# A change to a kernel

A Trainium2 kernel in Tile. Each change is traced through the code before it is run; then its result is given, and at the end why.

## The inputs

From the reference program:

~~~python
D_MODEL = 1024
BATCH = 1
SEQ = 512
DEPTH = 1
D_FF = 2816
D_PLE = 256
D_GMLP = D_MODEL
N_SGU_GROUPS = 4
CHUNK = 128
D_POOL = D_MODEL
POOL_WINDOWS = (2, 4, 8, 16)
N_POOL_GROUPS = len(POOL_WINDOWS)
D_IN = 2 * D_GMLP + D_POOL + 2 * D_MODEL
EPS = 1e-6
PLE_DIM = 256
D_MIX = D_MODEL
HEAD_DIM = 64
RMS_EPS = 1e-6
CONV_W = D_MIX // 4
CONV_K = 3
NSA_HEADS = 6
NSA_KV_HEADS = 2
NSA_GROUP = NSA_HEADS // NSA_KV_HEADS
NSA_W = NSA_HEADS * HEAD_DIM
NSA_KV_W = NSA_KV_HEADS * HEAD_DIM
CMP_BLOCK = 32
CMP_STRIDE = 16
SLC_BLOCK = 64
SLC_TOPK = 16
WIN = 512
Q_BLOCK = 128
FORCE_SCORE = 1e4
DIL_PAIRS = ((128, 1), (512, 4), (2048, 16))
DIL_HEADS_PER_PAIR = 2
DIL_HEADS = DIL_HEADS_PER_PAIR * len(DIL_PAIRS)
DIL_W = DIL_HEADS * HEAD_DIM
DIL_BLOCK = 128
IN_SIZES = ((CONV_W,) * 4
            + (NSA_W,) + (NSA_KV_W,) * 6
            + (NSA_HEADS * 3, NSA_W)
            + (DIL_W,) * 4)
D_IN_2 = sum(IN_SIZES)
_drawn_inputs = setup_inputs
def setup_inputs(seed=0):
    out = dict(first_inputs(seed))
    for name, value in second_inputs(seed + 1).items():
        if name != "x":
            out[name + "_2"] = value
    return out
def setup_inputs(seed=0):
    import zlib
    import numpy as np
    out = dict(_drawn_inputs(seed))
    spreads = {}
    factors = {'ffn1_pre_g': 4.346,
     'ffn1_post_g': 6.114,
     'mix_pre_g': 3.965,
     'sgu_norm_g': 23.774,
     'sgu_b': 8.0,
     'pool_scale': 6.094,
     'mix_post_g': 4.649,
     'ffn2_pre_g': 7.28,
     'ffn2_post_g': 8.0,
     'ple_pre_g': 8.0,
     'ple_post_g': 5.193,
     'norm_mix_2': 3.697,
     'conv_b_2': 34.098,
     'cmp_pe_2': 3.257,
     'p_2': 4.297,
     'w_ple_gate_2': 6.116,
     'w_ple_proj_2': 4.275}
    for name, (base, spread) in spreads.items():
        noise = np.random.default_rng([zlib.crc32(name.encode()), seed]).standard_normal(out[name].shape)
        drawn = base * np.exp(spread * noise) if base else spread * noise
        out[name] = __import__('jax').numpy.asarray(drawn.astype(out[name].dtype))
    for name, factor in factors.items():
        out[name] = (out[name] * factor).astype(out[name].dtype)
    return out
~~~

## The kernel

This version passes the check below. Parts that the changes do not touch are left out, as marked.

~~~python
import contextlib
from contextlib import ExitStack
import concourse.bass as bass
import concourse.tile as tile
from concourse import mybir
from concourse.masks import make_identity
from concourse._compat import with_exitstack
F32 = mybir.dt.float32
F32R = mybir.dt.float32r
I32 = mybir.dt.int32
AF = mybir.ActivationFunctionType
OP = mybir.AluOpType
AX = mybir.AxisListType
P = 128
T = 512
D = 1024
DK = D // P
# ... lines 18 to 20 left out
NEG = -1e30
HALVES = ((0, 256), (256, 512))
ALL = ((0, 512),)
G_FFN1_PRE, G_FFN1_POST, G_MIX_PRE, G_SGU, G_POOL, G_MIX_POST = 0, 8, 16, 24, 32, 40
G_FFN2_PRE, G_FFN2_POST, G_PLE_PRE, G_PLE_POST, G_MIX2 = 48, 56, 64, 72, 80
G_CONVW, G_CONVB = 88, 94
C_AB, C_AC, C_AH, C_AZ = 0, 256, 512, 768
C_NQ, C_KC, C_VC, C_KS, C_VS, C_KW, C_VW, C_G = 1024, 1408, 1536, 1664, 1792, 1920, 2048, 2176
C_NZ, C_DQ, C_DK, C_DV, C_DZ = 2194, 2578, 2962, 3346, 3730
class Weights:
    def __init__(self, nc, pool, ahead, bufs, raw_bufs, act):
        self.nc, self.pool, self.ahead, self.bufs, self.raw_bufs = nc, pool, ahead, bufs, raw_bufs
        self.act = act
        self.plan, self.ready, self.made, self.used = [], {}, 0, 0
        self.raws, self.specs = {}, []
    def add(self, pieces, nk, ncols, units):
        r = len(self.specs)
        self.specs.append((pieces, nk, ncols))
        for u in units or [None]:
            self.plan.append((r, u))
    def block(self, w, r0, nk, c0, ncols, split=128, act=False):
        src = w[r0:r0 + nk * P, c0:c0 + ncols].rearrange("(k p) c -> p k c", p=P)
# ... lines 43 to 47 left out
            t = self.pool.tile([P, 2048], F32, tag="raw", name=f"raw{r}", bufs=self.raw_bufs)
# ... lines 49 to 53 left out
    def split(self, hi, lo, src):
        self.nc.scalar.activation(hi, src, AF.Copy)
        self.nc.vector.tensor_tensor(lo, src, hi.bitcast(F32), op=OP.subtract)
    def split_act(self, src):
        nk, w = src.shape[1], src.shape[2]
# ... lines 59 to 66 left out
    def _make(self):
# ... lines 68 to 75 left out
        k0, k1, c0, c1 = u
        nk, w = k1 - k0, c1 - c0
# ... lines 78 to 80 left out
        lo = lo[:, :nk * w].rearrange("p (k c) -> p k c", c=w)
        self.split(hi, lo, v[:, k0:k1, c0:c1])
        self.ready[n] = [(hi[:, k, :], lo[:, k, :]) for k in range(nk)]
# ... lines 84 to 91 stand in the diff
        self.ensure(1)
# ... lines 93 to 103 stand in the diff
    tp = ctx.enter_context(tc.tile_pool(name="tmps", bufs=5))
    sp = ctx.enter_context(tc.tile_pool(name="smalls", bufs=12))
    wp = ctx.enter_context(tc.tile_pool(name="weights", bufs=1))
    pp = ctx.enter_context(tc.tile_pool(name="psum", bufs=8, space=bass.MemoryType.PSUM))
# ... lines 108 to 111 left out
    def act(dt=F32):
        return ap_.tile([P, T], dt, tag="a", name=nm("a"))
    def tmp(dt=F32):
        return tp.tile([P, T], dt, tag="t", name=nm("t"))
    def small(n, dt=F32):
        w = 16 if n <= 16 else 96
        return sp.tile([P, w], dt, tag=f"s{w}", name=nm("s"), bufs=24 if w == 16 else 4)[:, :n]
    def psum():
        return pp.tile([P, 512], F32, tag="ps", name=nm("ps"))
    W = Weights(nc, wp, 3, 4, 2, act)
# ... lines 122 to 128 left out
    w2in = a["w_in_2"]
    def w2(c0, n, **kw):
        W.block(w2in, 0, 8, c0, n, **kw)
# ... lines 132 to 137 left out
        src = a["w_in"][:, D + 256 * c:D + 256 * c + 256].rearrange("(k p) c -> p k c", p=P)
# ... lines 139 to 150 left out
    cols(a["w_o"], 0, D)
    add_ffn("ffn2_w_gate", "ffn2_w_up", "ffn2_w_down", 0)
# ... lines 153 to 160 stand in the diff
        W.add([(0, rows[:, C_DV:C_DV + 384].rearrange("(k p) c -> p k c", p=P))],
# ... lines 162 to 181 stand in the diff
    for c in (0, 512):
        for k0 in (0, 4):
            rows = a["w_ple_gate_2"][k0 * P:(k0 + 4) * P, c:c + 512]
# ... lines 185 to 191 left out
        t = wp.tile([P, 2048], F32, tag="raw", name=f"x{c}", bufs=2)
# ... lines 193 to 200 left out
    ident = cp.tile([P, P], F32, name="ident")
# ... lines 202 to 206 left out
    grow = tmp()[0:96, :P]
# ... lines 208 to 217 left out
    G = cp.tile([P, 96], F32, name="gains")
# ... lines 219 to 222 left out
        nc.scalar.activation(hi, src, AF.Copy, scale=gc)
        nc.vector.scalar_tensor_tensor(lo, src, gc, hi.bitcast(F32), op0=OP.mult, op1=OP.subtract)
    split = lambda src, hi, lo: W.split(hi, lo, src)
    def pair():
        return act(F32R), act(F32R)
    def power(col):
        nc.gpsimd.tensor_tensor(col, col, mhalf[:, :col.shape[1]], op=OP.pow)
    def col_to_row(col):
        ps = psum()
        for i in range(col.shape[1]):
            nc.tensor.transpose(ps[:, i * P:(i + 1) * P], col[:, i:i + 1].to_broadcast([P, P]), ident)
        return ps[:, :col.shape[1] * P]
    def mm_k(ps, parts, v, first, last, c0=0, t0=0, t1=T):
        (hi, lo), (xh, xl) = parts, v
        for j, (w, m) in enumerate(((hi, xh), (hi, xl), (lo, xh))):
            nc.tensor.matmul(ps[:, :t1 - t0], w[:, c0:c0 + P], m[:, t0:t1],
                             start=first and j == 0, stop=last and j == 2)
    def mm(ps, unit, xs, k0, first, last, c0=0, t0=0, t1=T):
        nk = len(unit)
        for k in range(nk):
            mm_k(ps, unit[k], xs[k0 + k], first and k == 0, last and k == nk - 1, c0, t0, t1)
    def mm_tok(ps, unit, xs, k0, i, first, last):
        nk = len(unit)
        for k in range(nk):
            (hi, lo), (xh, xl) = unit[k], xs[k0 + k]
            for j, (w, v) in enumerate(((hi, xh), (hi, xl), (lo, xh))):
                nc.tensor.matmul(ps[:, :w.shape[1]], v[:, i * P:(i + 1) * P], w,
                                 start=first and k == 0 and j == 0,
                                 stop=last and k == nk - 1 and j == 2)
    def unit_mm(xs):
# ... lines 253 to 258 stand in the diff
            self.row = act()
            self.seen = set()
            self.col = [None] * 4
        def add(self, src, hf, eng):
# ... lines 263 to 281 left out
        def to_row(self, hf):
            t0, t1 = HALVES[hf]
            nc.scalar.activation(self.row[:, t0:t1], col_to_row(self.c), AF.Copy)
    class State:
        pass
    S = State()
    pg = psum()
    nc.tensor.transpose(pg[:, :8], g0row, ident[:8, :8])
    nc.vector.tensor_copy(G0, pg[:, :8])
    xs = [pair() for _ in range(DK)]
    units0 = [[], []]
    S.open = [psum() for _ in range(4)]
    def open_k(k, units, pss, xs, t0=0, t1=T, hf=0):
        for u in range(4):
            mm_k(pss[u][:, t0:t1], units[u // 2][k], xs[k], k == 0, k == DK - 1, (u % 2) * P, t0, t1)
    for k in range(DK):
        ps = psum()
# ... lines 299 to 303 left out
        if k % 2 == 0:
            for j in range(2):
                units0[j] += W.split_act(raw0[j][k // 2])
        if k >= 2:
# ... lines 308 to 319 stand in the diff
    for c in range(2):
# ... lines 321 to 338 stand in the diff
            hk = h[k][:, t0:t1]
            (nc.gpsimd if k % 2 else nc.vector).tensor_tensor(u, f[k][:, t0:t1], fnorm.row[:, t0:t1],
                                                              op=OP.mult)
# ... lines 342 to 367 stand in the diff
            open_k(k, units, pss, xs, 256, 512)
            if k == 2:
                nn.column(0)
# ... lines 371 to 381 stand in the diff
            s = tmp()
            nc.vector.tensor_tensor(s, ps, row, op=OP.mult)
            nc.scalar.activation(s, s, AF.Silu)
            nc.gpsimd.tensor_tensor(s, s, row, op=OP.mult)
            return s
        def up_evac(ps, s):
            nc.vector.tensor_tensor(s, ps, s, op=OP.mult)
            hid.append(pair())
            split(s, *hid[-1])
# ... lines 391 to 399 stand in the diff
                        up_evac(S.open[2 + i], sil[i])
                    sil = []
# ... lines 402 to 410 stand in the diff
                    mm(pss[j], W.next(), hid, k0, k0 == 0, k0 == 16)
            for j in range(2):
                nc.scalar.activation(f[2 * mp + j], pss[j], AF.Copy)
# ... lines 414 to 442 stand in the diff
        nc.gpsimd.dma_start(ws_raw.rearrange("p (g s) -> p g s", g=4),
                            a["sgu_w"].rearrange("g t s -> t g s"))
        nc.gpsimd.affine_select(ws_raw, ws_raw, pattern=[[0, 4], [-1, P]], base=0,
                                channel_multiplier=1, compare_op=OP.is_ge, fill=0.0)
# ... lines 447 to 457 left out
        vn = [[act(), act()] for _ in range(4)]
        for c in range(4):
# ... lines 460 to 472 stand in the diff
            for hf in range(2):
# ... lines 474 to 480 left out
        ps = psum()
# ... lines 482 to 512 left out
        us = []
# ... lines 514 to 557 left out
        bs = [None] * DK
# ... lines 559 to 576 left out
        f = [act() for _ in range(DK)]
        fnorm = Norm()
        def evac(m, ps, hf):
# ... lines 580 to 590 stand in the diff
            nc.gpsimd.dma_start(raw[i].rearrange("p (i c) -> p i c", i=2),
                                src[i * 256:(i + 1) * 256].rearrange("(i p) c -> p i c", p=P))
        return raw
    def split_p(raw):
        res = []
        for k in range(2):
            ps = psum()
            for i in range(4):
                o = (i % 2) * 256 + k * P
                nc.tensor.transpose(ps[:, i * P:(i + 1) * P], raw[i // 2][:, o:o + P], ident)
            res.append(pair())
            split(ps, *res[-1])
# ... lines 603 to 609 stand in the diff
            for j in range(4):
                ps = psum()
                mm(ps, u, ps_, 0, True, True, c0=j * P)
# ... lines 613 to 620 stand in the diff
            s = tmp()[:, :t1 - t0]
            nc.vector.tensor_tensor(s, ps, row[:, t0:t1], op=OP.mult)
# ... lines 623 to 633 stand in the diff
        def F(n=1):
            for _ in range(n):
                if fill:
                    fill.pop(0)()
        def scaled(ps, func=None):
            t = act()
            nc.vector.tensor_tensor(t, ps, row, op=OP.mult)
            if func is not None:
                nc.scalar.activation(t, t, func)
            return t
        def feat(func=None):
            return scaled(unit_mm(xs), func)
        bmask = act()
        nc.gpsimd.memset(bmask[:, :384], 0.0)
        nc.gpsimd.affine_select(bmask[:, :256], bmask[:, :256], pattern=[[-1, 256]], base=128,
                                channel_multiplier=1, compare_op=OP.is_ge, fill=NEG)
        nc.gpsimd.affine_select(bmask[:, :256], bmask[:, :256], pattern=[[1, 256]], base=0,
                                channel_multiplier=-1, compare_op=OP.is_ge, fill=NEG)
# ... lines 652 to 667 stand in the diff
                                compare_op=OP.is_ge, fill=NEG)
        def score(ps, passes, i, n0, n1, mask, mx, dst):
            for j, (q, k, wide) in enumerate(passes):
                n = max(n1 - n0, 256) if wide else n1 - n0
                nc.tensor.matmul(ps[:, :n], q[:, i * P:(i + 1) * P], k[:, n0:n0 + n],
                                 start=j == 0, stop=j == len(passes) - 1)
            nc.vector.tensor_tensor_reduce(dst, ps[:, :n1 - n0], mask, op0=OP.add, op1=OP.max,
                                           scale=0.125, scalar=-3e38, accum_out=mx[:, i:i + 1])
# ... lines 676 to 684 left out
        def exps(ss, mx):
            den = small(4)
            for i in range(4):
                nc.scalar.activation(ss[i], ss[i], AF.Exp, bias=mx[:, i:i + 1],
                                     accum_out=den[:, i:i + 1])
            return den
        def scale_rows(ss, wt):
            for i in range(4):
                nc.vector.tensor_scalar(ss[i], ss[i], wt[:, i:i + 1], None, op0=OP.mult)
# ... lines 694 to 715 left out
        def values(po, pts, vst, v3, rows, first, last):
            if last:
                pts = pts[:1] + pts[2:] + pts[1:2]
            for x, (j, t) in enumerate(pts):
                nc.tensor.matmul(po[:, j * P:] if j < 3 else po[rows, j * P:],
                                 vst[:, j * P:(j + 1) * P] if j < 3 else v3, t,
                                 start=first and x == 0, stop=last and x == len(pts) - 1)
        def combine(po_e, po_o, z):
            t = act()
            nc.scalar.activation(t[0:64, :], po_e[64:128, :], AF.Copy)
            nc.vector.tensor_tensor(t[0:64, :], po_e[0:64, :], t[0:64, :], op=OP.add)
            nc.scalar.activation(t[64:128, :], po_o[0:64, :], AF.Copy)
            nc.vector.tensor_tensor(t[64:128, :], po_o[64:128, :], t[64:128, :], op=OP.add)
            nc.vector.tensor_tensor(t, t, z, op=OP.mult)
            p = pair()
# ... lines 731 to 768 stand in the diff
            nc.gpsimd.dma_start(perow, a["cmp_pe_2"].rearrange("s (j l) e -> (s j) (l e)", l=2))
# ... lines 770 to 775 left out
            for i, s in enumerate((0, 0, 1)):
# ... lines 777 to 784 stand in the diff
            nc.scalar.activation(k[1][0:64, :], raw[64:128, :], AF.Copy)
            nc.vector.tensor_copy(k[1][64:128, 0:T - 1], raw[64:128, 1:T])
            kx.append(k)
        def compress(s):
# ... lines 789 to 812 left out
        def compress_out():
# ... lines 814 to 819 left out
            for g in range(2):
# ... lines 821 to 826 left out
                for r in range(3):
                    nc.vector.tensor_copy(vb[32 * r:32 * r + 32, g, r, :],
# ... lines 829 to 836 stand in the diff
                hh = act(F32R)
                nc.scalar.activation(hh[0:64, :], raw[rows, :], AF.Copy)
                nc.scalar.activation(hh[64:128, :], raw[rows, :], AF.Copy)
                nc.vector.tensor_tensor(lo[rows, :], raw[rows, :], hh[rows, :].bitcast(F32),
# ... lines 841 to 848 stand in the diff
                src = slice(64 * e, 64 * e + 64)
                hr, lr = slice(64 * g, 64 * g + 64), slice(64 - 64 * g, 128 - 64 * g)
# ... lines 851 to 861 left out
        def nsa_values():
# ... lines 863 to 869 left out
            for i in range(4):
                v = tmp()[:, :256].rearrange("p (b e) -> p b e", b=4) if i < 3 else v3[0]
                nc.vector.tensor_scalar(v, pss[i][:, :256].rearrange("p (b e) -> p b e", b=4),
                                        norm.col[i], None, op0=OP.mult)
                nc.scalar.activation(gates[:, i, :], pss[i][:, 256:274], AF.Sigmoid,
# ... lines 875 to 958 stand in the diff
            t = scaled(unit_mm(xs))
# ... lines 960 to 969 left out
        def conv_z(c):
            z, o = feat(AF.Silu), conv["o", c]
# ... lines 972 to 994 stand in the diff
            sc = act()[:, :384]
            for r in range(3):
                hd = 3 * g + r
                rows = slice(64 * (hd % 2), 64 * (hd % 2) + 64)
# ... lines 999 to 1031 left out
        def nsa_scores(n):
# ... lines 1033 to 1036 left out
            ss, mx = causal_scores([(qst[hd], hh, True), (qst[hd][rows], lo[rows], True)], zmask)
            nc.vector.tensor_scalar(mx, mx, -1.0, None, op0=OP.mult)
            return ss, exps(ss, mx)
        def nsa_scale(n, ss, den):
            hd, b = jobs[n]
            nc.vector.reciprocal(den, den)
            nc.vector.tensor_tensor(den, den, gates[:, :, 3 * hd + 1 + b], op=OP.mult)
            scale_rows(ss, den)
        po = {}
        def nsa_values_mm(n, pts):
            hd, b = jobs[n]
            g = hd // 3
            rows = slice(64 * (hd % 2), 64 * (hd % 2) + 64)
            if b == 0:
                po[hd] = psum()
            values(po[hd], pts, vst[2 * b + g], v3[0][:, 2 * b + g, :], rows, b == 0, b == 1)
            if b == 0:
                nc.tensor.matmul(po[hd][rows, :], vblk[0][:, g, hd % 3, :], pcT[g][0:96, :],
# ... lines 1055 to 1061 stand in the diff
        st = cmp_probs(0, sc0)
        nsa_scale(0, *cur)
        cmp_transpose(0, st)
        sc1 = cmp_scores(1)
        prev = None
        for n in range(12):
# ... lines 1068 to 1070 left out
            prev = transposed(cur[0])
            if n == 0:
                st = cmp_probs(1, sc1)
            if n == 1:
# ... lines 1075 to 1095 stand in the diff
            nc.vector.tensor_tensor(h[m][:, t0:t1], h[m][:, t0:t1], ps, op=OP.add)
            split(h[m][:, t0:t1], hs[m][0][:, t0:t1], hs[m][1][:, t0:t1])
        for m in range(4):
# ... lines 1099 to 1110 stand in the diff
            nc.gpsimd.dma_start(nf[c], bass.AP(tensor=v.tensor, offset=v.offset + 512 * c,
                                               ap=[[0, P], [1, 512]]))
        g0 = W.next(False) + W.next(False)
        g1 = []
        for _ in range(4):
            g1 += W.next(False)
        for i in range(4):
# ... lines 1118 to 1145 left out
            for x, (c0, o) in enumerate(parts):
                if x == 0:
                    nc.scalar.activation(o, o, AF.Copy, scale=col)
                else:
                    nc.vector.tensor_scalar(o, o, col, None, op0=OP.mult)
                (nc.scalar if x == 0 else nc.sync).dma_start(
# ... lines 1152 to 1158 stand in the diff
        "mix_pre_g", "w_in", "sgu_norm_g", "sgu_w", "sgu_b", "pool_w", "pool_scale", "w_out_a",
        "w_out_b", "w_o", "mix_post_g", "ffn2_pre_g", "ffn2_w_gate", "ffn2_w_up", "ffn2_w_down",
# ... lines 1161 to 1181 left out
~~~

## The check

Each version is built for the chip and then run in the instruction-level simulator with its race detector on. The run must end, and the outputs must be finite and agree with the reference within bounds. A version can fail by a data race, a semaphore race, a deadlock, NaN or inf, wrong values, a read of memory that it has not written, or a refusal by the build. The simulator fills memory that was never written with NaN and refuses most reads of bytes that still belong to an earlier tile. Tile gives a tile its slot at its first write; tiles of one tag take their slots in the order in which the code first writes them, while other ready work may be reordered; a deadlock over slots is found when the kernel is built. The race detector takes semaphore waits and drains, with what follows from them, as order. Queue order serves between TensorE's matmuls and transposes, except in the row-tile case below; on another engine it does not order a compute instruction's write after an earlier compute instruction's read, whatever the distance. It also counts as data races, when nothing orders them, two engines on one PSUM bank and 32-partition quadrant, reads included; two matmuls from different row tiles of one tiling mode into one bank and quadrant; and two Pool instructions in which different Q7 cores both read or both write the same 16 partitions, the cores being counted from each operand's start partition. A wait on an engine's compute instruction covers its earlier compute instructions. Most reads of SBUF or PSUM bytes last written under another tensor's name are refused, padding included.

## Change 1, to the kernel above

~~~diff
--- before.py
+++ after.py
@@ -84,8 +84,8 @@
     def ensure(self, n):
         while self.made < min(self.used + n, len(self.plan)):
             self._make()
-    def fill(self):
-        while (self.made < min(self.used + self.ahead, len(self.plan))
+    def fill(self, n):
+        while (self.made < min(self.used + n, len(self.plan))
                and self.plan[self.made][1] is not None):
             self._make()
     def next(self, fill=True):
@@ -93,11 +93,12 @@
         n = self.used
         self.used += 1
         if fill:
-            self.fill()
+            self.fill(self.ahead)
         return self.ready.pop(n)
 @with_exitstack
 def kernel_body(ctx: ExitStack, tc: tile.TileContext, a: dict, out: bass.AP):
     nc = tc.nc
+    ctx.enter_context(tc.manual_schedule())
     a = {n: (v[0] if len(v.shape) > 1 and v.shape[0] == 1 else v) for n, v in a.items()}
     cp = ctx.enter_context(tc.tile_pool(name="consts", bufs=1))
     ap_ = ctx.enter_context(tc.tile_pool(name="acts", bufs=60))
@@ -153,8 +154,22 @@
     cols(a["ple_w_gate"], 0, 512, True)
     W.block(a["ple_w_proj"], 0, 2, 0, D, 512)
     cols(a["ple_w_gate"], 512, D)
-    w2(C_DQ, 256, act=True)
-    w2(C_DQ + 256, 256, act=True)
+    w2(C_KC, 256, act=True)
+    W.add([(0, w2in[:, C_KS:C_KS + 128].rearrange("(k p) c -> p k c", p=P)),
+           (128, w2in[:, C_KW:C_KW + 128].rearrange("(k p) c -> p k c", p=P))], 8, 256, None)
+    w2(C_NQ, 256)
+    w2(C_NQ + 256, 128)
+    for k0, nk, units in ((0, 6, ((0, 3), (3, 6))), (6, 2, ((0, 2),))):
+        rows = w2in[k0 * P:(k0 + nk) * P]
+        W.add([(0, rows[:, C_VS:C_VS + 128].rearrange("(k p) c -> p k c", p=P)),
+               (128, rows[:, C_VW:C_VW + 146].rearrange("(k p) c -> p k c", p=P))],
+              nk, 274, [(x, y, 0, 274) for x, y in units])
+    w2(C_NZ, 128)
+    for c in (C_AB, C_AC, C_AH, C_AZ):
+        w2(c, 256)
+    w2(C_NZ + 128, 256)
+    w2(C_DQ, 256)
+    w2(C_DQ + 256, 256)
     w2(C_DK + 128, 256)
     for k0 in (0, 4):
         rows = w2in[k0 * P:(k0 + 4) * P]
@@ -162,20 +177,6 @@
               4, 384, [(0, 2, 0, 384), (2, 4, 0, 384)])
     w2(C_DZ, 256)
     w2(C_DZ + 256, 128)
-    w2(C_KC, 256)
-    w2(C_KS, 128)
-    w2(C_KW, 128)
-    w2(C_NQ, 256)
-    w2(C_NQ + 256, 128)
-    for k0, nk, units in ((0, 6, ((0, 3), (3, 6))), (6, 2, ((0, 2),))):
-        rows = w2in[k0 * P:(k0 + nk) * P]
-        W.add([(0, rows[:, C_VS:C_VS + 128].rearrange("(k p) c -> p k c", p=P)),
-               (128, rows[:, C_VW:C_VW + 146].rearrange("(k p) c -> p k c", p=P))],
-              nk, 274, [(x, y, 0, 274) for x, y in units])
-    w2(C_NZ, 256)
-    w2(C_NZ + 256, 128)
-    for c in (C_AB, C_AC, C_AH, C_AZ):
-        w2(c, 256)
     W.block(a["w_ple_proj_2"], 0, 2, 0, D, 512)
     cols(a["w_out_2"], 0, 512, True)
     cols(a["w_out_2"], 512, D)
@@ -253,6 +254,14 @@
         ps = psum()
         mm(ps, W.next(), xs, 0, True, True)
         return ps
+    def unit_mm_finish(xs):
+        u = W.next()
+        ps = psum()
+        mm(ps, u[:4], xs, 0, True, False)
+        S.finish[0]()
+        mm(ps, u[4:], xs, 4, False, True)
+        S.finish[1]()
+        return ps
     class Norm:
         def __init__(self):
             self.acc = act()
@@ -308,12 +317,6 @@
             open_k(k - 2, units0, S.open, xs)
     for k in (6, 7):
         open_k(k, units0, S.open, xs)
-    W.ensure(3)
-    pg = psum()
-    nc.tensor.transpose(pg[:, :96], grow, ident[:96, :96])
-    nc.vector.tensor_copy(G, pg[:, :96])
-    for g in (G_FFN1_POST, G_FFN2_POST):
-        nc.vector.tensor_scalar(G[:, g:g + 8], G[:, g:g + 8], 0.5, None, op0=OP.mult)
     S.row = act()
     S.xs = xs
     ss = small(8)
@@ -321,18 +324,24 @@
         for i in range(4):
             sq = tmp()
             nc.scalar.activation(sq, xt[c][:, i, :], AF.Square, accum_out=ss[:, 2 * i + c:2 * i + c + 1])
+    pg = psum()
+    nc.tensor.transpose(pg[:, :96], grow, ident[:96, :96])
+    nc.vector.tensor_copy(G, pg[:, :96])
+    for g in (G_FFN1_POST, G_FFN2_POST):
+        nc.vector.tensor_scalar(G[:, g:g + 8], G[:, g:g + 8], 0.5, None, op0=OP.mult)
+    W.ensure(3)
     col0 = small(4)
     nc.vector.tensor_tensor(col0, ss[:, 0:8:2], ss[:, 1:8:2], op=OP.add)
     nc.vector.tensor_scalar(col0, col0, 1.0 / D, EPS, op0=OP.mult, op1=OP.add)
     power(col0)
-    S.finish = lambda: nc.scalar.activation(S.row, col_to_row(col0), AF.Copy)
+    S.finish = (lambda: None, lambda: nc.scalar.activation(S.row, col_to_row(col0), AF.Copy))
     def boundary(g_post, g_pre, f, fnorm, tail_mm, tail_evac):
         W.ensure(2)
-        for j in range(2):
-            tail_mm(j, 0)
-            tail_evac(j, 0)
+        for p in tail_mm[0]:
+            p()
+        tail_evac(0)
         nn = Norm()
-        xs = [pair() for _ in range(DK)]
+        xs = [None] * DK
         def chain(hf, k):
             t0, t1 = HALVES[hf]
             u = tmp()[:, :t1 - t0]
@@ -342,26 +351,28 @@
             nc.vector.scalar_tensor_tensor(hk, u, gcol(g_post, k), hk, op0=OP.mult, op1=OP.add)
             split_gain(hk, gcol(g_pre, k), xs[k][0][:, t0:t1], xs[k][1][:, t0:t1])
             nn.add(hk, hf, nc.gpsimd)
-        tail_mm(0, 1)
+        tail_mm[1][0]()
         fnorm.column(0)
-        tail_mm(1, 1)
+        tail_mm[1][1]()
         fnorm.to_row(0)
+        for p in tail_mm[1][2:]:
+            p()
+        for k in range(DK):
+            xs[k] = pair()
+        for k in range(5):
+            chain(0, k)
+        tail_evac(1)
         units = [W.next(False), W.next(False)]
+        pss = [psum() for _ in range(4)]
         for k in range(3):
+            open_k(k, units, pss, xs, 0, 256)
+        fnorm.column(1)
+        for k in range(5, 8):
             chain(0, k)
-        for j in range(2):
-            tail_evac(j, 1)
-        pss = [psum() for _ in range(4)]
-        open_k(0, units, pss, xs, 0, 256)
-        fnorm.column(1)
-        open_k(1, units, pss, xs, 0, 256)
         for k in range(3, 6):
-            chain(0, k)
-        open_k(2, units, pss, xs, 0, 256)
+            open_k(k, units, pss, xs, 0, 256)
         fnorm.to_row(1)
         for k in range(6, 8):
-            chain(0, k)
-        for k in range(3, 8):
             open_k(k, units, pss, xs, 0, 256)
         for k in range(8):
             chain(1, k)
@@ -371,11 +382,9 @@
             if k == 4:
                 nn.to_row(0)
         W.ensure(1)
-        def finish():
-            nn.column(1)
-            nn.to_row(1)
-        S.xs, S.row, S.norm, S.open, S.finish = xs, nn.row, nn, pss, finish
-    def ffn(g_post, g_pre):
+        S.xs, S.row, S.norm, S.open = xs, nn.row, nn, pss
+        S.finish = (lambda: nn.column(1), lambda: nn.to_row(1))
+    def ffn(g_post, g_pre, extra=None):
         xs, row = S.xs, S.row
         hid = []
         def gate_evac(ps):
@@ -391,9 +400,8 @@
         for fp in range(1, FK // 2):
             sil = []
             for j in range(2):
-                ps = unit_mm(xs)
+                ps = unit_mm_finish(xs) if fp == 1 and j == 0 else unit_mm(xs)
                 if fp == 1 and j == 0:
-                    S.finish()
                     for i in range(2):
                         sil.append(gate_evac(S.open[i]))
                     for i in range(2):
@@ -402,9 +410,13 @@
                 sil.append(gate_evac(ps))
             for j in range(2):
                 up_evac(unit_mm(xs), sil[j])
+        if extra is not None:
+            S.load()
         f = [act() for _ in range(DK)]
         fnorm = Norm()
         for mp in range(3):
+            if mp == 1 and extra is not None:
+                extra()
             pss = [psum(), psum()]
             for k0 in (0, 8, 16):
                 for j in range(2):
@@ -414,29 +426,31 @@
                 for hf, (t0, t1) in enumerate(HALVES):
                     fnorm.add(pss[j][:, t0:t1], hf, nc.gpsimd)
         pss = [[psum(), psum()] for _ in range(2)]
-        for k0 in (0, 8):
+        for j in range(2):
+            u = W.next()
+            for hf, (t0, t1) in enumerate(HALVES):
+                mm(pss[hf][j], u, hid, 0, True, False, t0=t0, t1=t1)
+        us = [W.next(False) for _ in range(4)]
+        def part(x, hf):
+            t0, t1 = HALVES[hf]
+            mm(pss[hf][x % 2], us[x], hid, 8 + 8 * (x // 2), False, x > 1, t0=t0, t1=t1)
+        def tail_evac(hf):
+            t0, t1 = HALVES[hf]
             for j in range(2):
-                u = W.next()
-                for hf, (t0, t1) in enumerate(HALVES):
-                    mm(pss[hf][j], u, hid, k0, k0 == 0, False, t0=t0, t1=t1)
-        us = [W.next(), W.next()]
-        def tail_mm(j, hf):
-            t0, t1 = HALVES[hf]
-            mm(pss[hf][j], us[j], hid, 16, False, True, t0=t0, t1=t1)
-        def tail_evac(j, hf):
-            t0, t1 = HALVES[hf]
-            nc.scalar.activation(f[6 + j][:, t0:t1], pss[hf][j][:, :256], AF.Copy)
-            fnorm.add(pss[hf][j][:, :256], hf, nc.vector)
-        boundary(g_post, g_pre, f, fnorm, tail_mm, tail_evac)
-    def last_two(src, evac):
-        us, pss = [W.next(False), W.next(False)], [psum(), psum()]
-        def tail_mm(j, hf):
+                nc.scalar.activation(f[6 + j][:, t0:t1], pss[hf][j][:, :256], AF.Copy)
+                fnorm.add(pss[hf][j][:, :256], hf, nc.vector)
+        boundary(g_post, g_pre, f, fnorm,
+                 [[lambda x=x, hf=hf: part(x, hf) for x in range(4)] for hf in range(2)], tail_evac)
+    def last_units(n, src, evac):
+        us, pss = [W.next(False) for _ in range(n)], [psum() for _ in range(n)]
+        def part(j, hf):
             t0, t1 = HALVES[hf]
             mm(pss[j][:, t0:t1], us[j], src, 0, True, True, t0=t0, t1=t1)
-        def tail_evac(j, hf):
+        def tail_evac(hf):
             t0, t1 = HALVES[hf]
-            evac(6 + j, pss[j][:, t0:t1], hf)
-        return tail_mm, tail_evac
+            for j in range(n):
+                evac(8 - n + j, pss[j][:, t0:t1], hf)
+        return [[lambda j=j, hf=hf: part(j, hf) for j in range(n)] for hf in range(2)], tail_evac
     def mixer():
         xs, row = S.xs, S.row
         wsT, bbc, ws_raw = act(), act(), act()
@@ -460,13 +474,15 @@
             pss = [psum(), psum()]
             for hf in range(2):
                 if hf == 0:
-                    us = [W.next(), W.next()]
+                    us = [W.next(False), W.next(False)]
+                    W.fill(2)
                 for i in range(2):
                     t = 2 * hf + i
                     for q in range(2):
                         mm_tok(pss[hf][:, 256 * i:256 * i + 256], us[q], xs, 4 * q, t, q == 0, q == 1)
+                    if c == 0 and hf == 0:
+                        S.finish[i]()
                 if c == 0 and hf == 0:
-                    S.finish()
                     for ps in S.open:
                         sga.append(sig(ps))
                     norm = S.norm
@@ -580,11 +596,11 @@
             t0, t1 = HALVES[hf]
             nc.scalar.activation(f[m][:, t0:t1], ps, AF.Copy)
             fnorm.add(ps, hf, nc.vector)
-        for m in range(6):
+        for m in range(5):
             ps = unit_mm(y)
             for hf, (t0, t1) in enumerate(HALVES):
                 evac(m, ps[:, t0:t1], hf)
-        boundary(G_MIX_POST, G_FFN2_PRE, f, fnorm, *last_two(y, evac))
+        boundary(G_MIX_POST, G_FFN2_PRE, f, fnorm, *last_units(3, y, evac))
     def load_p(src):
         raw = [act(), act()]
         for i in range(2):
@@ -603,7 +619,7 @@
         return res
     def ple():
         xs, row = S.xs, S.row
-        ps_ = split_p(load_p(a["p"]))
+        ps_ = S.p
         e = []
         for q in range(2):
             u = W.next()
@@ -613,8 +629,8 @@
                 t = act()
                 nc.scalar.activation(t, ps, AF.Copy)
                 e.append(t)
-            if q == 0:
-                S.finish()
+                if q == 0 and j in (1, 3):
+                    S.finish[j // 2]()
         fnorm = Norm()
         def evac(m, ps, hf):
             t0, t1 = HALVES[hf]
@@ -623,11 +639,11 @@
             nc.scalar.activation(s, s, AF.Sigmoid)
             nc.vector.tensor_tensor(e[m][:, t0:t1], s, e[m][:, t0:t1], op=OP.mult)
             fnorm.add(e[m][:, t0:t1], hf, nc.vector)
-        for m in range(6):
+        for m in range(5):
             ps = S.open[m] if m < 4 else unit_mm(xs)
             for hf, (t0, t1) in enumerate(HALVES):
                 evac(m, ps[:, t0:t1], hf)
-        boundary(G_PLE_POST, G_MIX2, e, fnorm, *last_two(xs, evac))
+        boundary(G_PLE_POST, G_MIX2, e, fnorm, *last_units(3, xs, evac))
     def second():
         xs, row = S.xs, S.row
         fill = []
@@ -652,16 +668,6 @@
         cmask = bmask[:, 256:384]
         nc.gpsimd.affine_select(cmask, cmask, pattern=[[P, 4], [-16, 32]], base=-31,
                                 channel_multiplier=1, compare_op=OP.is_ge, fill=NEG)
-        smask = []
-        for dil in (4, 16):
-            it = ap_.tile([P, T], I32, tag="a", name=f"it{dil}")
-            nc.gpsimd.iota(it, pattern=[[-1, T]], base=T, channel_multiplier=1)
-            nc.vector.tensor_scalar(it, it, dil - 1, None, op0=OP.bitwise_and)
-            m = act()
-            nc.vector.tensor_scalar(m, it, 0.0, NEG, op0=OP.not_equal, op1=OP.mult)
-            nc.gpsimd.affine_select(m, m, pattern=[[-1, T]], base=384, channel_multiplier=1,
-                                    compare_op=OP.is_ge, fill=NEG)
-            smask.append(m)
         zmask = act()
         nc.gpsimd.memset(zmask, 0.0)
         nc.gpsimd.affine_select(zmask, zmask, pattern=[[-1, T]], base=384, channel_multiplier=1,
@@ -731,38 +737,6 @@
             split(t, *p)
             return p
         y = [None] * DK
-        dq, dk = [], []
-        def dqk(lst, ps):
-            raw = scaled(ps)
-            if lst:
-                p = pair()
-                split(raw, *p)
-                lst.append(p)
-            else:
-                lst.append(raw)
-        ps = unit_mm(xs)
-        S.finish()
-        norm = S.norm
-        for lst, p in zip((dq, dq, dq, dk, dk), S.open + [ps]):
-            dqk(lst, p)
-        dqk(dk, unit_mm(xs))
-        dvst, dv = [act(F32R) for _ in range(4)], [act(), act()]
-        pss = [psum() for _ in range(4)]
-        for q in range(4):
-            u = W.next()
-            for i in range(4):
-                mm_tok(pss[i], u, xs, 2 * q, i, q == 0, q == 3)
-        for i in range(4):
-            c = norm.col[i]
-            nc.vector.tensor_scalar(dv[0][:, i * P:(i + 1) * P], pss[i][:, :P], c, None, op0=OP.mult)
-            t = (tmp() if i < 3 else dv[1])[:, :256]
-            nc.vector.tensor_scalar(t, pss[i][:, P:384], c, None, op0=OP.mult)
-            for hd in range(4):
-                split(t[:, 64 * hd:64 * hd + 64], dvst[hd][:, i * P:i * P + 64],
-                      dvst[hd][:, i * P + 64:(i + 1) * P])
-        dz, nz = [], []
-        for _ in range(3):
-            fill.append(lambda: dz.append(feat(AF.Silu)))
         w1, cw2, pecol = [], cp.tile([64, 3, 64], F32, name="cw2"), cp.tile([P, 32], F32, name="pecol")
         def load_cmp():
             perow = tmp()[0:32, :P]
@@ -777,8 +751,8 @@
                 nc.gpsimd.dma_start(cw2[:, i, :], a["cmp_w2_2"][s])
             return perow
         kx, s1 = [], []
-        def kv_raw():
-            raw = feat()
+        def kv_raw(ps):
+            raw = scaled(ps)
             k = [act(), act()]
             nc.vector.tensor_copy(k[0][0:64, :], raw[0:64, :])
             nc.scalar.activation(k[0][64:128, 0:T - 1], raw[0:64, 1:T], AF.Copy)
@@ -829,8 +803,8 @@
                                           ps[32 * r:32 * r + 32, :64])
             vblk[0] = vb
         kst = {}
-        def keys(br):
-            raw = feat()
+        def keys(br, ps):
+            raw = scaled(ps)
             lo = act(F32R)
             for g in range(2):
                 rows = slice(64 * g, 64 * g + 64)
@@ -841,8 +815,8 @@
                                         op=OP.subtract)
                 kst[br, g] = (hh, lo)
         nq, qst = [], []
-        def queries(c):
-            raw = feat()
+        def queries(c, ps):
+            raw = scaled(ps)
             nq.append(raw)
             for e in range(2):
                 g = (2 * c + e) // 3
@@ -875,84 +849,22 @@
                                      scale=norm.col[i])
                 for b in range(4):
                     split(v[:, b], vst[b][:, i * P:i * P + 64], vst[b][:, i * P + 64:(i + 1) * P])
-        def load_p2():
-            S.p2raw = load_p(a["p_2"])
-        fill += [kv_raw, kv_raw, lambda: (compress(0), keys("s")),
-                 lambda: (compress(1), keys("w")), lambda: (compress_out(), queries(0)),
-                 lambda: queries(1), lambda: queries(2), nsa_values]
-        def dil_scores(j):
-            rows = slice(64 * j, 64 * j + 64)
-            band = [act(), act()]
-            bs = [band[0][:, 0:128], band[0][:, 128:384], band[1][:, 0:256], band[1][:, 256:512]]
-            mx = small(4)
-            pb = [psum(), psum()]
-            for i in range(4):
-                n0, n1 = max(i - 1, 0) * P, (i + 1) * P
-                score(pb[i // 2][:, 256 * (i % 2):], [(dq[0][rows], dk[0][rows], False)], i, n0, n1,
-                      bmask[:, 256 - (n1 - n0):256], mx, bs[i])
-            sets, mxs = [bs], [mx]
-            for x in range(2):
-                (qh, ql), (kh, kl) = dq[1 + x], dk[1 + x]
-                ss, m = causal_scores([(qh[rows], kh[rows], True), (qh[rows], kl[rows], True),
-                                       (ql[rows], kh[rows], True)], smask[x])
-                sets.append(ss)
-                mxs.append(m)
-            nc.vector.tensor_tensor(mx, mx, mxs[1], op=OP.max)
-            nc.vector.tensor_tensor(mx, mx, mxs[2], op=OP.max)
-            nc.vector.tensor_scalar(mx, mx, -1.0, None, op0=OP.mult)
-            return sets, [exps(ss, mx) for ss in sets]
-        def dil_scale(sets, dens):
-            den = dens[0]
-            nc.vector.tensor_tensor(den, den, dens[1], op=OP.add)
-            nc.vector.tensor_tensor(den, den, dens[2], op=OP.add)
-            nc.vector.reciprocal(den, den)
-            for ss in sets:
-                scale_rows(ss, den)
-        pband = psum()
-        def band_values(j, bs):
-            rows = slice(64 * j, 64 * j + 64)
-            for i in range(4):
-                pt = psum()
-                n = 2 if i else 1
-                for x in range(n):
-                    nc.tensor.transpose(pt[:, x * P:(x + 1) * P], bs[i][:, x * P:(x + 1) * P], ident)
-                pf = tmp()
-                nc.scalar.activation(pf[:, :n * P], pt[:, :n * P], AF.Copy)
-                yield
-                for x in range(n):
-                    kt = i - n + 1 + x
-                    nc.tensor.matmul(pband[rows, i * P:(i + 1) * P],
-                                     dv[0][:, kt * P + 64 * j:kt * P + 64 * j + 64],
-                                     pf[:, x * P:(x + 1) * P], start=x == 0, stop=x == n - 1)
-        pos = {}
-        for j in range(2):
-            rows = slice(64 * j, 64 * j + 64)
-            sets, dens = dil_scores(j)
-            F()
-            dil_scale(sets, dens)
-            pts = transposed(sets[1])
-            F()
-            pts2 = transposed(sets[2])
-            po = psum()
-            values(po, pts, dvst[j], dv[1][:, 64 * j:64 * j + 64], rows, True, True)
-            pos[j, 0] = po
-            gens = band_values(j, sets[0])
-            F()
-            po = psum()
-            values(po, pts2, dvst[2 + j], dv[1][:, 128 + 64 * j:192 + 64 * j], rows, True, True)
-            pos[j, 1] = po
-            for _ in gens:
-                pass
-            if j == 0:
-                S.perow = load_cmp()
-        t = act()
-        nc.vector.tensor_tensor(t, pband, dz[0], op=OP.mult)
-        y[5] = pair()
-        split(t, *y[5])
-        for x in range(2):
-            y[6 + x] = combine(pos[0, x], pos[1, x], dz[1 + x])
-        while fill:
-            F()
+        S.perow = load_cmp()
+        ps = unit_mm_finish(xs)
+        norm = S.norm
+        kv_raw(S.open[0])
+        kv_raw(S.open[1])
+        keys("s", S.open[2])
+        keys("w", S.open[3])
+        queries(0, ps)
+        ps = unit_mm(xs)
+        compress(0)
+        queries(1, ps)
+        ps = unit_mm(xs)
+        compress(1)
+        queries(2, ps)
+        nsa_values()
+        compress_out()
         conv = {}
         def conv_h(c):
             z = pads[c][:, 14:]
@@ -972,23 +884,25 @@
             nc.gpsimd.tensor_tensor(o, o, z, op=OP.mult)
             y[c] = pair()
             split(o, *y[c])
-        for _ in range(3):
-            fill.append(lambda: nz.append(feat(AF.Silu)))
+        dq, dk, dz, nz = [], [], [], []
+        def dqk(lst, ps):
+            raw = scaled(ps)
+            if lst:
+                p = pair()
+                split(raw, *p)
+                lst.append(p)
+            else:
+                lst.append(raw)
+        nz_fill = lambda: nz.append(feat(AF.Silu))
+        fill.append(nz_fill)
         for part in "bc":
             for c in range(2):
                 fill.append(lambda part=part, c=c: conv.update({(part, c): feat()}))
-        fill += [lambda: conv_h(0), lambda: conv_h(1), lambda: conv_z(0), lambda: conv_z(1)]
-        e2 = [[None, None] for _ in range(4)]
-        def e2_part(c):
-            if c == 0:
-                S.p2 = split_p(S.p2raw)
-            u = W.next()
-            for i in range(4):
-                ps = psum()
-                mm_tok(ps, u, S.p2, 0, i, True, True)
-                e2[i][c] = act()
-                nc.scalar.activation(e2[i][c], ps, AF.Copy)
-        fill += [lambda: e2_part(0), lambda: e2_part(1)]
+        fill += [lambda: conv_h(0), lambda: conv_h(1), lambda: conv_z(0), lambda: conv_z(1),
+                 nz_fill, nz_fill]
+        for lst in (dq, dk):
+            for _ in range(3):
+                fill.append(lambda lst=lst: dqk(lst, unit_mm(xs)))
         pcT = [None, None]
         def cmp_scores(g):
             pe = [psum(), psum()]
@@ -1055,7 +969,6 @@
                                  start=False, stop=False)
             if b == 1 and hd % 2:
                 y[2 + hd // 2] = combine(po[hd - 1], po[hd], nz[hd // 2])
-        load_p2()
         sc0 = cmp_scores(0)
         cur = nsa_scores(0)
         F()
@@ -1075,21 +988,145 @@
                 cmp_transpose(1, st)
             if nxt is not None:
                 nsa_scale(n + 1, *nxt)
-            F()
+            F(2 if n in (6, 8, 9, 10) else 1)
             cur = nxt
+        nsa_values_mm(11, prev)
         F(9)
-        W.ensure(2)
-        return y, e2, lambda: nsa_values_mm(11, prev)
-    def tail_block(y, e2, last_head):
+        smask = []
+        for dil in (4, 16):
+            it = ap_.tile([P, T], I32, tag="a", name=f"it{dil}")
+            nc.gpsimd.iota(it, pattern=[[-1, T]], base=T, channel_multiplier=1)
+            nc.vector.tensor_scalar(it, it, dil - 1, None, op0=OP.bitwise_and)
+            m = act()
+            nc.vector.tensor_scalar(m, it, 0.0, NEG, op0=OP.not_equal, op1=OP.mult)
+            nc.gpsimd.affine_select(m, m, pattern=[[-1, T]], base=384, channel_multiplier=1,
+                                    compare_op=OP.is_ge, fill=NEG)
+            smask.append(m)
+        S.p2raw = load_p(a["p_2"])
+        dvst, dv = [act(F32R) for _ in range(4)], [act(), act()]
+        pss = [psum() for _ in range(4)]
+        for q in range(4):
+            u = W.next()
+            for i in range(4):
+                mm_tok(pss[i], u, xs, 2 * q, i, q == 0, q == 3)
+        for i in range(4):
+            c = norm.col[i]
+            nc.vector.tensor_scalar(dv[0][:, i * P:(i + 1) * P], pss[i][:, :P], c, None, op0=OP.mult)
+            t = (tmp() if i < 3 else dv[1])[:, :256]
+            nc.vector.tensor_scalar(t, pss[i][:, P:384], c, None, op0=OP.mult)
+            for hd in range(4):
+                split(t[:, 64 * hd:64 * hd + 64], dvst[hd][:, i * P:i * P + 64],
+                      dvst[hd][:, i * P + 64:(i + 1) * P])
+        for _ in range(3):
+            dz.append(feat(AF.Silu))
+        e2 = [[None, None] for _ in range(4)]
+        e2u = []
+        def e2_part(c, i):
+            if c == 0 and i == 0:
+                S.p2 = split_p(S.p2raw)
+            if i == 0:
+                e2u.append(W.next(False))
+            ps = psum()
+            mm_tok(ps, e2u[c], S.p2, 0, i, True, True)
+            e2[i][c] = act()
+            nc.scalar.activation(e2[i][c], ps, AF.Copy)
+        for c in range(2):
+            for i in (0, 2):
+                fill.append(lambda c=c, i=i: (e2_part(c, i), e2_part(c, i + 1)))
+        opened = []
+        def open_out(k, first=False, last=False):
+            if not opened:
+                W.ensure(2)
+                opened.extend([[W.next(False), W.next(False)], [psum() for _ in range(4)]])
+            for u in range(4):
+                mm_k(opened[1][u], opened[0][u // 2][k], y[k], first, last, (u % 2) * P)
+        for k in range(5):
+            fill.append(lambda k=k: open_out(k, k == 0))
+        def dil_scores(j):
+            rows = slice(64 * j, 64 * j + 64)
+            band = [act(), act()]
+            bs = [band[0][:, 0:128], band[0][:, 128:384], band[1][:, 0:256], band[1][:, 256:512]]
+            mx = small(4)
+            pb = [psum(), psum()]
+            for i in range(4):
+                n0, n1 = max(i - 1, 0) * P, (i + 1) * P
+                score(pb[i // 2][:, 256 * (i % 2):], [(dq[0][rows], dk[0][rows], False)], i, n0, n1,
+                      bmask[:, 256 - (n1 - n0):256], mx, bs[i])
+            sets, mxs = [bs], [mx]
+            for x in range(2):
+                (qh, ql), (kh, kl) = dq[1 + x], dk[1 + x]
+                ss, m = causal_scores([(qh[rows], kh[rows], True), (qh[rows], kl[rows], True),
+                                       (ql[rows], kh[rows], True)], smask[x])
+                sets.append(ss)
+                mxs.append(m)
+            nc.vector.tensor_tensor(mx, mx, mxs[1], op=OP.max)
+            nc.vector.tensor_tensor(mx, mx, mxs[2], op=OP.max)
+            nc.vector.tensor_scalar(mx, mx, -1.0, None, op0=OP.mult)
+            return sets, [exps(ss, mx) for ss in sets]
+        def dil_scale(sets, dens):
+            den = dens[0]
+            nc.vector.tensor_tensor(den, den, dens[1], op=OP.add)
+            nc.vector.tensor_tensor(den, den, dens[2], op=OP.add)
+            nc.vector.reciprocal(den, den)
+            for ss in sets:
+                scale_rows(ss, den)
+        pband = psum()
+        def band_values(j, bs):
+            rows = slice(64 * j, 64 * j + 64)
+            for i in range(4):
+                pt = psum()
+                n = 2 if i else 1
+                for x in range(n):
+                    nc.tensor.transpose(pt[:, x * P:(x + 1) * P], bs[i][:, x * P:(x + 1) * P], ident)
+                pf = tmp()
+                nc.scalar.activation(pf[:, :n * P], pt[:, :n * P], AF.Copy)
+                yield
+                for x in range(n):
+                    kt = i - n + 1 + x
+                    nc.tensor.matmul(pband[rows, i * P:(i + 1) * P],
+                                     dv[0][:, kt * P + 64 * j:kt * P + 64 * j + 64],
+                                     pf[:, x * P:(x + 1) * P], start=x == 0, stop=x == n - 1)
+        pos, pts = {}, {}
+        def dil_values(j, x):
+            rows = slice(64 * j, 64 * j + 64)
+            po = psum()
+            values(po, pts.pop((j, x)), dvst[2 * x + j],
+                   dv[1][:, 128 * x + 64 * j:128 * x + 64 * j + 64], rows, True, True)
+            pos[j, x] = po
+        s0, d0 = dil_scores(0)
+        F()
+        dil_scale(s0, d0)
+        s1_, d1 = dil_scores(1)
+        F()
+        pts[0, 0] = transposed(s0[1])
+        dil_scale(s1_, d1)
+        F()
+        pts[0, 1] = transposed(s0[2])
+        dil_values(0, 0)
+        F()
+        for _ in band_values(0, s0[0]):
+            pass
+        dil_values(0, 1)
+        pts[1, 0] = transposed(s1_[1])
+        F()
+        pts[1, 1] = transposed(s1_[2])
+        dil_values(1, 0)
+        for _ in band_values(1, s1_[0]):
+            pass
+        F()
+        t = act()
+        nc.vector.tensor_tensor(t, pband, dz[0], op=OP.mult)
+        y[5] = pair()
+        split(t, *y[5])
+        y[6] = combine(pos[0, 0], pos[1, 0], dz[1])
+        dil_values(1, 1)
+        F(9)
+        y[7] = combine(pos[0, 1], pos[1, 1], dz[2])
+        for k in (5, 6, 7):
+            open_out(k, False, k == 7)
+        return y, e2, opened[1]
+    def tail_block(y, e2, pss):
         hs = [pair() for _ in range(DK)]
-        units = [W.next(False), W.next(False)]
-        pss = [psum() for _ in range(4)]
-        order = (5, 6, 7, 0, 1, 2, 3, 4)
-        for x, k in enumerate(order):
-            if x == 2:
-                last_head()
-            for u in range(4):
-                mm_k(pss[u], units[u // 2][k], y[k], x == 0, x == DK - 1, (u % 2) * P)
         W.ensure(3)
         def evac(m, ps, hf):
             t0, t1 = HALVES[hf] if hf is not None else (0, T)
@@ -1099,12 +1136,12 @@
             evac(m, pss[m], None)
         for m in range(4, 6):
             evac(m, unit_mm(y), None)
-        tail_mm, tail_evac = last_two(y, evac)
+        tail_mm, tail_evac = last_units(2, y, evac)
         W.ensure(2)
         for hf in range(2):
-            for j in range(2):
-                tail_mm(j, hf)
-                tail_evac(j, hf)
+            for p in tail_mm[hf]:
+                p()
+            tail_evac(hf)
         nf = [act(), act()]
         for c in range(2):
             v = a["norm_final_2"]
@@ -1152,7 +1189,10 @@
                     out[0, i * P:(i + 1) * P, c0:c0 + o.shape[1]], o)
     ffn(G_FFN1_POST, G_MIX_PRE)
     mixer()
-    ffn(G_FFN2_POST, G_PLE_PRE)
+    def p_parts():
+        S.p = split_p(S.praw)
+    S.load = lambda: setattr(S, "praw", load_p(a["p"]))
+    ffn(G_FFN2_POST, G_PLE_PRE, p_parts)
     ple()
     tail_block(*second())
 _INS = ["x", "p", "ffn1_pre_g", "ffn1_w_gate", "ffn1_w_up", "ffn1_w_down", "ffn1_post_g",
~~~

### Trace

1. The diff, hunk by hunk.
 - `Weights.fill(n)`: the lookahead becomes a parameter; `next` passes `self.ahead`.
 - `tc.manual_schedule()` is entered at the top of the kernel.
 - The weight plan for the second half is reordered: KC/VC, KS+KW in one block, NQ, VS/VW/gates, NZ, conv, then DQ, DK, DV, DZ.
 - `unit_mm_finish` runs half a unit's matmuls, `finish[0]`, the other half, `finish[1]`.
 - Opening: the gains transpose and `W.ensure(3)` move below the squares; `S.finish` becomes a pair.
 - `boundary`: `tail_mm` is a list of parts, `xs` pairs are made later, and the order of chains and `open_k` changes.
 - `ffn`: `extra` loads and splits `p`; the last four weight units are held together.
 - `last_units(n, ...)` replaces `last_two`; mixer and ple use n=3.
 - Mixer and ple: `finish` is split into two calls.
 - `second`: NSA and conv come first, the dilated heads last; `smask`, `load_p(p_2)`, `dv` move down; `e2_part` is per tile; `open_out` opens four PSUM accumulators for w_out_2 inside the dilated phase.
 - `tail_block` takes the opened accumulators.

2. `fill` and the held units. In `ffn`, `us = [W.next(False) for _ in range(4)]` follows two `W.next()`. The constructor takes `W = Weights(nc, wp, 3, 4, 2, act)`, so `bufs` is 4. The fill after the second `W.next()` makes three further units while one is in use: four. The fourth of `us` waits for the slot of the `j == 1` unit, whose matmuls are written above that line. That release does not depend on anything later, so it closes.

3. Plan against consumption in `second`. The boundary after ple takes two act units: `w2(C_KC, 256)` and KS+KW. `S.open` has four accumulators: columns 0–127 and 128–255 of each, hence KC, VC, KS, KW. They feed `kv_raw(S.open[0])`, `kv_raw(S.open[1])`, `keys("s", S.open[2])`, `keys("w", S.open[3])`. Next `unit_mm_finish` meets the first NQ unit and `unit_mm` the next two, then `nsa_values` the VS/VW units. `fill` then holds nz, four `feat` for b and c, two `conv_h`, two `conv_z`, two nz, three dq, three dk: the plan has NZ(128), AB, AC, AH, AZ (two units each), NZ(256), DQ(256), DQ+256 (256, which spans into DK since C_DK = C_DQ+384), DK+128. The orders match, provided "b" and "c" are the first two projections; the unit splitting is partly left out.

4. PSUM in `boundary`. For `ffn`, `pss` holds four tail banks, and `column`/`to_row` take short-lived ones. The four new `pss` are first written by `open_k(0, ...)`, which is written after `tail_evac(1)`; by then all four tail banks have been read. With `last_units(3)` only three banks are held. `fnorm.column(1)` sits beside four open banks. No shortage appears.

5. `unit_mm_finish` in `ffn`: four in `S.open`, one `ps`, and one `col_to_row` bank make six. The accumulation in `ps` has its own bank, so the transposes of `finish` cannot clear its written-bits; the Trainium skill states that a clearing matmul acts on its own 2 KiB bank. It closes.

6. `p_parts`: `S.load()` runs before `f` is made, and `extra()` at `mp == 1`, before that trip's `pss`. The first `ffn` has `extra=None`. `S.load` is set before the second call, so `S.praw` exists. `ps_ = S.p` is written by then. It closes.

7. The fill list before the dilated phase. It has 1 + 4 + 4 + 2 + 6 = 17 entries. The printed pops are `F()` after `nsa_scores(0)`, twelve loop trips with four of them doubled (16), and `F(9)`. That is enough, and any unseen pop can only empty it sooner. So `fill` is empty when the nine new entries go in: four `e2_part` pairs, then five `open_out`.

8. Do the dilated phase's PSUM tiles fit in eight? The pool is `tc.tile_pool(name="psum", bufs=8, ...)`, one tag "ps", one bank each. Walking the printed calls:
 - `F()` 1 after `dil_scores(0)`: e2 c=0, i=0,1; its banks are copied out at once.
 - `F()` 2 after `dil_scores(1)`: e2 c=0, i=2,3.
 - `F()` 3 after `dil_scale(s1_, d1)`: e2 c=1, i=0,1.
 - `dil_values(0, 0)` writes `pos[0,0]`: 1 held.
 - `F()` 4: e2 c=1, i=2,3.
 - `band_values(0, s0[0])` writes `pband`: 2 held; each `pt` comes and goes.
 - `dil_values(0, 1)` writes `pos[0,1]`: 3 held.
 - `pts[1, 0] = transposed(s1_[1])`: transient banks.
 - `F()` 5: `open_out(0, True)`. `for u in range(4): mm_k(opened[1][u], ...)` first-writes all four: 7 held.
 - `pts[1, 1] = transposed(s1_[2])`: transient banks within the one left (its body is left out).
 - `dil_values(1, 0)` writes `pos[1,0]`: 8 held.
 - `band_values(1, s1_[0])`, i=0: `pt = psum()` and `nc.tensor.transpose(pt[...], ...)` need a ninth.

9. Can any of the eight be freed before that transpose?
 - `pband` is last read by `nc.vector.tensor_tensor(t, pband, dz[0], op=OP.mult)`, which needs rows 64–127, written only by `band_values(1, ...)`, whose matmuls read `pf`, copied from `pt`. It waits on the ninth.
 - `pos[0,0]` and `pos[1,0]` are read by `y[6] = combine(...)`, written after `y[5]`.
 - `pos[0,1]` is read by `y[7] = combine(...)`, later still.
 - The four open banks are stopped at `open_out(k, False, k == 7)` and read in `tail_block`.

10. Could the `combine` for `y[6]` be moved ahead, since its inputs are ready? `manual_schedule` suggests the written order, but the question can be settled without it. `combine` begins with `t = act()`, tag "a". The `t = act()` that receives `pband` times `dz[0]` is first written earlier in that tag, and tiles of one tag are first written in code order. That earlier write needs `pband`, thus `pt`. So `combine` cannot run first. Likewise the `pos[1,1]` bank and every later "ps" tile queue behind `pt`. The cycle is: `pt` needs a bank; the banks wait for `y[5]` or later; `y[5]` needs `pt`.

11. Could the count be one too high because `opened` is allocated lazily? The `psum()` calls take no slot, but `mm_k` writes all four in the fifth pop. Could the fifth pop be something else? The four `e2` lambdas come from `for c in range(2): for i in (0, 2)`, and they go first, so the fifth is `open_out(0)`. A hidden pop would only open the banks sooner. The count stands.

12. Remaining place: `tail_block` copies from `pss` before `last_units(2, ...)`; four plus later banks are within eight. Nothing earlier than step 8 was found.

13. Weighing. The closed steps leave one fault: eight PSUM banks held with a ninth demanded by `band_values(1, ...)` before any can be released. It follows from the printed lines on every schedule, and a slot cycle is found at the build, ahead of any simulation. The forecast is a deadlock over PSUM slots.

Verdict before the run: it deadlocks (chance of passing: 4 in 100).

### Result

The version deadlocked.

~~~text
DeadlockException: Deadlock detected!
Tile raw128_12508 (needed by I-12509, InstDMACopy from kernel.py::51) is waiting for a slot of tag 'raw' of pool 'weights' (bufs=2); all of that tag's slots are held by raw126_12270, raw127_12498.
Tile ps_1458_12338 (needed by I-12339, InstMatmult from kernel.py::1080) is waiting for a slot of tag 'ps' of pool 'psum' (bufs=8); all of that tag's slots are held by ps_1324_11857, ps_1405_12166, ps_1418_12218, ps_1444_12288, ps_1445_12289, ps_1446_12290, ps_1447_12291, ps_1457_12330.
If the tiles on a line above must be live at the same time, raise bufs= for their tag or give some of them another tag.
  line 1218, in kernel: with tile.TileContext(nc) as tc:
~~~

## Trying a fix

Steps 8 and 9 found it: `ps_1458` is `pt` in `band_values(1, ...)`; the holders are `pband` 1324, `pos` 1405, 1418 and 1457, and the opened 1444 to 1447. Moving `dil_values(1, 0)` behind the band frees one bank. The `raw` line likely only follows from that stall.

~~~diff
--- before.py
+++ after.py
@@ -1111,7 +1111,7 @@
         F()
         pts[1, 1] = transposed(s1_[2])
-        dil_values(1, 0)
         for _ in band_values(1, s1_[0]):
             pass
+        dil_values(1, 0)
         F()
         t = act()
~~~

Seven banks stay held during the second band, so each `pt` uses the eighth. `pos[1, 0]` then takes it; `pband` and the `y[6]` combine free three before `pos[1, 1]`. The band takes no `act` tile, so keeping `pts[1, 0]` longer adds no peak there. The remaining risks are a second fault hidden behind the deadlock: the `raw` line may be one of its own, and the left-out weight and `act` code or a race has not been tested. Chance of passing: 77 in 100.

The patched version passed the check.

The pass confirms that freeing one bank breaks the cycle, and that the "raw" wait was no fault of its own, since no weights line was edited. The patch cures the fault for the check; it was not run on a chip. It keeps the early `open_out` and gives up the written place of `dil_values(1, 0)` ahead of the second band. One bank is left there, so each `pt` must wait until the previous one is copied.

## Why change 1 failed

A PSUM slot is taken at its first write, and the tiles of one tag take their slots in the order of the code. This is the check's rule, and the full tag in the message agrees with it. When all eight banks are held, the next first write can therefore go on only if one of them can be released without it.

Before the change, the same phase kept `pband` and at most four `pos` banks. The four output accumulators were made in `tail_block`, after the combines of the dilated heads, so these tiles left at least three banks for each `pt`.

On a chip. The build stops while the instructions are being ordered, so no program exists and nothing reaches a chip.

The trace in hindsight. The forecast of a deadlock was right, by the real cause. Steps 8 to 10 decided it and hold: seven banks at the fifth pop, eight after `dil_values(1, 0)`, and a ninth needed by the next transpose. Recounted: 17 fill entries, at least 26 pops (1 + 16 + 9), and nine new entries with `open_out(0)` fifth. The trace did not foresee the "raw" wait, which went away with the bank cycle.

Steps 3, 5 and 8 lean partly on left-out bodies (unit splitting, `Norm.column`, `transposed`). The patched version passed with the same plan order and the same `unit_mm_finish`, so the proviso of step 3 and the written-bits argument of step 5 now have a run behind them.

To carry over. When a change opens long-lived PSUM accumulators inside a phase that already keeps result banks, count the live banks at each first write. Where all of them are held, check that the last read of at least one can run without the next bank.
